# A change to a kernel

A Trainium2 kernel in Tile for eight cores. Each change is traced through the code before it is run; then its result is given, and at the end why.

## The inputs

From the reference program:

~~~python
D_MODEL = 2048
BATCH = 1
SEQ = 256
DEPTH = 1
ATTN_HEADS = 16
ATTN_HEAD_DIM = 128
ATTN_W = ATTN_HEADS * ATTN_HEAD_DIM
SSM_HEADS = 32
SSM_HEAD_DIM = 64
SSM_W = SSM_HEADS * SSM_HEAD_DIM
MIX_W = ATTN_W + SSM_W
SSM_GROUPS = 8
SSM_HEADS_PER_GROUP = SSM_HEADS // SSM_GROUPS
SSM_STATE = 128
CONV_WIDTH = 5
CONV_DIM = SSM_W + 2 * SSM_GROUPS * SSM_STATE
CHUNK = 128
IN_W = 3 * ATTN_W + SSM_W + CONV_DIM + 2 * SSM_HEADS
DILATED_PATTERNS = ((128, 1), (512, 4), (2048, 16))
BLK = 64
NUM_BUCKETS = 32
MAX_DISTANCE = 1024
NEG_INF = -1e30
D_FF = 4 * D_MODEL
EPS = 1e-6
kernel_name = "hybrid_dilated_attn_ssd_block"
_drawn_inputs = setup_float32
def setup_float32(seed: int = 0) -> dict:
    key = jax.random.key(0)
    ks = jax.random.split(key, 20)
    f32 = jnp.float32
    nrm = lambda k, shape, s: jax.random.normal(k, shape, f32) * s
    dt0 = jnp.exp(jax.random.uniform(ks[8], (DEPTH, 2, SSM_HEADS), f32,
                                     math.log(1e-3), math.log(1e-1)))
    return {
        "x": nrm(ks[0], (BATCH, SEQ, D_MODEL), 1.0),
        "norm_mix_g": 1.0 + nrm(ks[1], (DEPTH, D_MODEL), 0.02),
        "w_in": nrm(ks[2], (DEPTH, D_MODEL, IN_W), D_MODEL ** -0.5),
        "q_norm_g": 1.0 + nrm(ks[3], (DEPTH, ATTN_HEAD_DIM), 0.02),
        "k_norm_g": 1.0 + nrm(ks[4], (DEPTH, ATTN_HEAD_DIM), 0.02),
        "rel_bias": nrm(ks[5], (NUM_BUCKETS, ATTN_HEADS), 0.5),
        "conv_w": nrm(ks[6], (DEPTH, CONV_WIDTH, CONV_DIM), CONV_WIDTH ** -0.5),
        "conv_b": nrm(ks[7], (DEPTH, CONV_DIM), 0.01),
        "dt_bias": dt0 + jnp.log(-jnp.expm1(-dt0)),
        "a_log": jnp.log(jax.random.uniform(ks[9], (DEPTH, 2, SSM_HEADS), f32, 1.0, 16.0)),
        "d_skip": 1.0 + nrm(ks[10], (DEPTH, SSM_HEADS), 0.1),
        "ssd_norm_g": 1.0 + nrm(ks[11], (DEPTH, SSM_W), 0.02),
        "w_out": nrm(ks[12], (DEPTH, MIX_W, D_MODEL), MIX_W ** -0.5),
        "norm_mlp_g": 1.0 + nrm(ks[13], (DEPTH, D_MODEL), 0.02),
        "w_up": nrm(ks[14], (DEPTH, D_MODEL, D_FF), D_MODEL ** -0.5),
        "w_down": nrm(ks[15], (DEPTH, D_FF, D_MODEL), D_FF ** -0.5),
    }
def setup_float32(seed=0):
    import zlib
    import numpy as np
    out = dict(_drawn_inputs(seed))
    spreads = {}
    factors = {'norm_mix_g': 2.921,
     'q_norm_g': 8.0,
     'k_norm_g': 8.0,
     'conv_b': 5.512,
     'ssd_norm_g': 4.533,
     'norm_mlp_g': 3.404}
    for name, (base, spread) in spreads.items():
        noise = np.random.default_rng([zlib.crc32(name.encode()), seed]).standard_normal(out[name].shape)
        drawn = base * np.exp(spread * noise) if base else spread * noise
        out[name] = __import__('jax').numpy.asarray(drawn.astype(out[name].dtype))
    for name, factor in factors.items():
        out[name] = (out[name] * factor).astype(out[name].dtype)
    return out
def setup_inputs():
    return {k: jnp.asarray(v).astype(jnp.bfloat16) for k, v in setup_float32(0).items()}
~~~

## The kernel

This version passes the check below.

~~~python
import math
import numpy as np
import ml_dtypes
import concourse.bass as bass
import concourse.tile as tile
from concourse import mybir
BF = mybir.dt.bfloat16
F32 = mybir.dt.float32
AL = mybir.AluOpType
AF = mybir.ActivationFunctionType
AX = mybir.AxisListType
FR = mybir.dt.float32r
EPS = 1e-6
GROUPS = [list(range(8))]
def input_shard_spec():
    c = ("core_a", "core_b", "hbm")
    return {
        "rel_bias": (None, c),
        "dt_bias": (None, None, c),
        "a_log": (None, None, c),
        "d_skip": (None, c),
        "ssd_norm_g": (None, c),
        "norm_mlp_g": (None, c),
        "w_out": (None, None, c),
        "w_up": (None, None, c),
        "w_down": (None, None, c),
    }
def _consts():
    i = np.arange(128)
    eye = np.eye(128, dtype=np.float32)
    rev = eye[::-1]
    up = (i[:, None] <= i[None, :]).astype(np.float32)
    lo = (i[:, None] >= i[None, :]).astype(np.float32)
    one = np.ones((128, 128), np.float32)
    mats = [up, one, lo]
    big = np.concatenate(mats, axis=1).astype(ml_dtypes.bfloat16)
    eye = np.concatenate([eye, rev], axis=1)
    d = np.arange(512) - 255
    nb, max_exact = 16, 8
    n = np.abs(d)
    nf = np.maximum(n, 1).astype(np.float32)
    large = max_exact + (np.log(nf / np.float32(max_exact)) / np.float32(math.log(1024 / max_exact))
                         * np.float32(nb - max_exact)).astype(np.int32)
    large = np.minimum(large, nb - 1)
    bucket = (d > 0) * nb + np.where(n < max_exact, n, large)
    onehot = (np.arange(32)[:, None] == bucket[None, :]).astype(np.float32)
    mult = (n <= 64).astype(np.int64) + (d % 4 == 0) + (d % 16 == 0)
    logc = np.where(mult > 0, np.log(np.maximum(mult, 1)), -1e30).astype(np.float32)
    hi = logc.astype(ml_dtypes.bfloat16).astype(np.float32)
    lo_ = np.where(mult > 0, logc - hi, 0.0)
    onehot = np.concatenate([onehot, hi[None], lo_[None]]).astype(ml_dtypes.bfloat16)
    return eye.astype(ml_dtypes.bfloat16), big, onehot
def kernel(tc, ins, outs):
    nc = tc.nc
    eye_np, big_np, onehot_np = _consts()
    eye_d = nc.inline_tensor(eye_np, name="ceye")
    big_d = nc.inline_tensor(big_np, name="cbig")
    onehot_d = nc.inline_tensor(onehot_np, name="conehot")
    x, w_in = ins["x"], ins["w_in"]
    out = outs[0]
    with (
        tc.sbuf_pool(name="sb", bufs=1) as sb,
        tc.psum_pool(name="ps", bufs=8) as pp,
        tc.tile_pool(name="dr", bufs=1, space=bass.MemoryType.DRAM) as dr,
        tc.manual_schedule(engines={mybir.EngineType.PE}),
    ):
        def ps(name, dt=F32):
            return pp.tile([128, 512] if dt == F32 else [128, 1024], dt, name=name, tag="ps")
        def rsqrt(o, i, bias=0.0):
            nc.scalar.activation(o, i, AF.Ln, bias=bias)
            return nc.scalar.activation(o, o, AF.Exp, scale=-0.5)
        def dep(cls, inst, deps):
            for d in deps:
                tc.add_manual_dep(inst.ins, d.ins.name,
                                  mybir.DependencyInfo(cls, mybir.DependencyReason.DATA), reason="order")
            return inst
        def after(inst, *deps):
            return dep(mybir.DependencyClass.Sync, inst, deps)
        def behind(inst, *deps):
            return dep(mybir.DependencyClass.NoSync, inst, deps)
        nc.scalar.preload_act_table_set("natural_log_exp_and_others")
        eps = sb.tile([128, 1], F32, name="eps")
        nc.vector.memset(eps[:], EPS)
        warm = sb.tile([128, 512], BF, name="warm", tag="ysq")
        nc.vector.memset(warm[:], 0.0)
        xt = sb.tile([128, 2, 2048], BF, name="xt", tag="xt")
        def xload(q, g):
            q.dma_start(out=xt[:, :, g * 512:(g + 1) * 512],
                        in_=x[0, :, g * 512:(g + 1) * 512].rearrange("(t p) c -> p t c", p=128))
        xload(nc.sync, 0)
        xload(nc.sync, 1)
        eyes = sb.tile([128, 256], BF, name="eyes")
        nc.scalar.dma_start(out=eyes[:], in_=eye_d[:, :])
        ident, rev = eyes[:, 0:128], eyes[:, 128:256]
        grow = sb.tile([16, 128], BF, name="grow")
        nc.scalar.dma_start(out=grow[:], in_=ins["norm_mix_g"][0, :].rearrange("(r c) -> r c", c=128))
        xload(nc.scalar, 2)
        xload(nc.scalar, 3)
        relb = sb.tile([34, 2], BF, name="relb")
        nc.vector.memset(relb[32:34, :], 1.0)
        nc.scalar.dma_start(out=relb[0:32, :], in_=ins["rel_bias"][:, :])
        onehot = sb.tile([34, 512], BF, name="onehot", tag="oh")
        nc.scalar.dma_start(out=onehot[:], in_=onehot_d[:, :])
        pid = nc.sync.partition_id()
        pidg = nc.gpsimd.partition_id()
        wqk = sb.tile([128, 2, 16, 256], BF, name="wqk", tag="wqk")
        wq, wk = wqk[:, 0], wqk[:, 1]
        wct = sb.tile([128, 16, 512], BF, name="wc", tag="wc")
        wc = wct[:]
        wB = sb.tile([128, 2, 16, 256], BF, name="wB", tag="wB")
        wv, wz = wB[:, 0], wB[:, 1]
        wdt = sb.tile([128, 16, 8], BF, name="wdt")
        def wload(dst, start, n, i, kk=8):
            nc.sync.dma_start(
                out=dst[:, i * kk:(i + 1) * kk, :],
                in_=w_in[0, i * kk * 128:(i + 1) * kk * 128, bass.ds(start, n)].rearrange("(k p) c -> p k c", p=128))
        wload(wq, pid * 256, 256, 0, 4)
        wload(wq, pid * 256, 256, 1, 4)
        wload(wk, pid * 256 + 2048, 256, 0)
        wload(wq, pid * 256, 256, 1)
        wload(wk, pid * 256 + 2048, 256, 1)
        for i in range(2):
            wload(wc[:, :, 0:256], pid * 256 + 8192, 256, i)
        for d in range(2):
            nc.sync.dma_start(out=wdt[:, :, 4 * d:4 * d + 4],
                              in_=w_in[0, :, bass.ds(pid * 4 + 12288 + 32 * d, 4)].rearrange("(k p) c -> p k c", p=128))
        for i in range(2):
            wload(wc[:, :, 256:384], pid * 128 + 10240, 128, i)
            wload(wc[:, :, 384:512], pid * 128 + 11264, 128, i)
        prow = sb.tile([4, 128], BF, name="prow")
        nc.sync.dma_start(out=prow[0:2, :], in_=ins["norm_mlp_g"][0, :].rearrange("(r c) -> r c", c=128))
        nc.sync.dma_start(out=prow[2:4, :], in_=ins["ssd_norm_g"][0, :].rearrange("(r c) -> r c", c=128))
        dsk = sb.tile([128, 4], BF, name="dsk")
        nc.sync.dma_start(out=dsk[:], in_=ins["d_skip"][0:1, :].to_broadcast([128, 4]))
        for i in range(2):
            wload(wz, pid * 256 + 6144, 256, i)
        for i in range(2):
            wload(wv, pid * 256 + 4096, 256, i)
        crow = sb.tile([20, 128], BF, name="crow")
        for c in range(4):
            off = [0, 128, 2048, 3072][c]
            step = 256 if c < 2 else 128
            nc.gpsimd.dma_start(out=crow[c * 5:5 + c * 5, :],
                                in_=ins["conv_w"][0, :, bass.ds(pidg * step + off, 128)])
        dtb = sb.tile([128, 8], BF, name="dtb")
        nc.gpsimd.dma_start(out=dtb[:], in_=ins["dt_bias"][0:1].rearrange("o d h -> o (d h)").to_broadcast([128, 8]))
        alog = sb.tile([128, 8], BF, name="alog")
        nc.gpsimd.dma_start(out=alog[:], in_=ins["a_log"][0:1].rearrange("o d h -> o (d h)").to_broadcast([128, 8]))
        gqk = sb.tile([2, 128], BF, name="gqk")
        nc.gpsimd.dma_start(out=gqk[0:1, :], in_=ins["q_norm_g"][:, :])
        nc.gpsimd.dma_start(out=gqk[1:2, :], in_=ins["k_norm_g"][:, :])
        cst = sb.tile([128, 384], BF, name="cst")
        nc.gpsimd.dma_start(out=cst[:], in_=big_d[:, :])
        U, ones, L_ = [cst[:, i * 128:(i + 1) * 128] for i in range(3)]
        wo = sb.tile([128, 32, 256], BF, name="wo")
        for i in (2, 3, 0, 1):
            nc.sync.dma_start(out=wo[:, i * 8:(i + 1) * 8, :],
                              in_=ins["w_out"][0, i * 1024:(i + 1) * 1024, :].rearrange("(k p) c -> p k c", p=128))
        wu = sb.tile([128, 16, 1024], BF, name="wu")
        wuv = wu[:].rearrange("p (r c) n -> c p r n", c=2)
        wus = ins["w_up"][0].rearrange("(r c p) n -> c p r n", c=2, p=128)
        def load_up(c, i):
            return nc.sync.dma_start(out=wuv[c, :, i * 2:(i + 1) * 2, :], in_=wus[c, :, i * 2:(i + 1) * 2, :])
        for i in range(4):
            load_up(i // 4, i % 4)
        uplate = [lambda i=i: load_up(1, i) for i in range(4)]
        onesrow = sb.tile([1, 256], BF, name="onesrow")
        nc.vector.memset(onesrow[:], 0.5)
        o256 = sb.tile([128, 128], BF, name="o256")
        nc.vector.memset(o256[:], 1.0 / 256.0)
        onesr = sb.tile([128, 128], FR, name="onesr")
        nc.gpsimd.tensor_scalar(onesr[:], o256[:], 256.0, None, AL.mult)
        xp = sb.tile([128, 4, 260], BF, name="xp")
        nc.vector.memset(xp[:, :, 0:2], 0.0)
        nc.vector.memset(xp[:, :, 258:260], 0.0)
        wm_ps = ps("wm_ps")
        for i in range(8):
            nc.tensor.matmul(wm_ps[:], lhsT=warm[:, 0:128], rhs=warm[:], start=True, stop=True)
        gT_ps = ps("gT_ps", BF)
        nc.tensor.transpose(gT_ps[:, 0:16], grow[:], ident[0:16, 0:16])
        gT = sb.tile([128, 16], F32, name="gT")
        nc.vector.tensor_copy(gT[:], gT_ps[:, 0:16])
        hT = sb.tile([128, 16, 256], BF, name="hT")
        ha = hv = None
        def xtr(kg):
            nonlocal ha, hv
            tp = [ps(f"xT{kg}{e}", BF) for e in range(2)]
            for j in range(4):
                k = kg * 4 + j
                for t in range(2):
                    o = (j // 2) * 256 + t * 128
                    nc.tensor.transpose(tp[j % 2][:, o:o + 128], xt[:, t, k * 128:(k + 1) * 128], ident)
            for j in range(4):
                k = kg * 4 + j
                src = tp[j % 2][:, (j // 2) * 256:(j // 2) * 256 + 256]
                if j % 2 == 0:
                    hv = nc.vector.tensor_scalar(hT[:, k, :], src, gT[:, k:k + 1], None, AL.mult)
                else:
                    ha = nc.scalar.activation(hT[:, k, :], src, AF.Copy, scale=gT[:, k:k + 1])
        q_ps, k_ps = ps("q_ps"), ps("k_ps")
        def qkproj(o, w, k0):
            for k in range(k0, k0 + 8):
                for t in range(2):
                    nc.tensor.matmul(o[:, t * 256:(t + 1) * 256], lhsT=hT[:, k, t * 128:(t + 1) * 128], rhs=w[:, k, :],
                                     start=(k == 0 and t == 0), stop=(k == 15 and t == 1))
        xtr(0)
        xtr(1)
        qkproj(q_ps, wq, 0)
        xtr(2)
        xtr(3)
        qkproj(k_ps, wk, 0)
        rb_ps = ps("rb_ps")
        nc.tensor.matmul(rb_ps[0:2, :], lhsT=relb[:], rhs=onehot[:], start=True, stop=True)
        rbt = sb.tile([2, 512], FR, name="rbt", tag="zt")
        nc.vector.tensor_copy(rbt[:], rb_ps[0:2, :])
        rbd = dr.tile([2, 512], FR, name="rbd")
        nc.gpsimd.dma_start(out=rbd[:], in_=rbt[:])
        cbr = sb.tile([1, 512], BF, name="cbr")
        nc.gpsimd.dma_start(out=cbr[:, 256:384], in_=ins["conv_b"][0:1, bass.ds(pidg * 128 + 2048, 128)])
        nc.gpsimd.dma_start(out=cbr[:, 384:512], in_=ins["conv_b"][0:1, bass.ds(pidg * 128 + 3072, 128)])
        nc.gpsimd.dma_start(out=cbr[:, 0:256], in_=ins["conv_b"][0:1, bass.ds(pidg * 256, 256)])
        xown = sb.tile([128, 2, 256], BF, name="xown")
        xo = nc.gpsimd.dma_start(out=xown[:], in_=x[0, :, bass.ds(pidg * 256, 256)].rearrange("(t p) c -> p t c", p=128))
        revr = sb.tile([128, 128], FR, name="revr")
        nc.gpsimd.tensor_copy(revr[:], rev)
        identf = sb.tile([128, 128], F32, name="identf")
        nc.gpsimd.tensor_copy(identf[:], ident)
        cT_ps = ps("cT_ps", BF)
        nc.tensor.transpose(cT_ps[:, 0:20], crow[:], ident[0:20, 0:20])
        cT = sb.tile([128, 20], F32, name="cT")
        behind(nc.vector.tensor_copy(cT[:], cT_ps[:, 0:20]), hv)
        diagw = sb.tile([128, 20, 128], BF, name="diagw")
        for i in range(20):
            dgi = behind(nc.gpsimd.tensor_scalar(diagw[:, i, :], ident, cT[:, i:i + 1], 0.5, AL.mult, AL.mult), xo)
        R = sb.tile([128, 2, 384], FR, name="R", tag="R")
        src = rbd[:]
        win = bass.AP(tensor=src.tensor, offset=src.offset, ap=[[1, 128], [512, 2], [1, 384]])
        behind(nc.gpsimd.dma_start(out=R[:], in_=win), dgi)
        junk = sb.tile([128, 2, 2048], BF, name="junk", tag="M")
        ssx = sb.tile([128, 2], F32, name="ssx")
        behind(nc.scalar.activation(junk[:, 0], xt[:, 0, :], AF.Square, accum_out=ssx[:, 0:1]), ha)
        behind(nc.vector.scalar_tensor_tensor(junk[:, 1], xt[:, 1, :], 1.0, xt[:, 1, :], AL.mult, AL.mult, accum_out=ssx[:, 1:2]), hv)
        ms1 = sb.tile([128, 2], F32, name="ms1")
        nc.vector.tensor_scalar(ms1[:], ssx[:], 1.0 / 2048.0, EPS, AL.mult, AL.add)
        s1 = sb.tile([128, 2], F32, name="s1")
        rsqrt(s1[:], ms1[:])
        em1 = sb.tile([128, 2], F32, name="em1")
        nc.vector.tensor_scalar(em1[:], ms1[:], EPS, None, AL.mult)
        dg = sb.tile([128, 2, 128], FR, name="dg")
        for t in range(2):
            nc.vector.tensor_scalar(dg[:, t, :], ident, s1[:, t:t + 1], None, AL.mult)
        Abc = sb.tile([128, 8], F32, name="Abc")
        behind(nc.scalar.activation(Abc[:], alog[:], AF.Exp), ha)
        behind(nc.vector.tensor_scalar(Abc[:], Abc[:], -1.0, None, AL.mult), hv)
        qkproj(q_ps, wq, 8)
        qkproj(k_ps, wk, 8)
        dt_ps = ps("dt_ps")
        s1bc_ps = ps("s1bc_ps")
        nc.tensor.matmul(s1bc_ps[:, 0:256], lhsT=onesr[:], rhs=dg[:].rearrange("p a b -> p (a b)"), start=True, stop=True)
        s1bc = sb.tile([128, 256], F32, name="s1bc")
        nc.vector.tensor_copy(s1bc[:], s1bc_ps[:, 0:256])
        qn = sb.tile([128, 2, 4, 128], F32, name="qn", tag="E")
        sq = sb.tile([128, 2, 4, 128], BF, name="sq", tag="t4")
        ssq = sb.tile([128, 2, 4], F32, name="ssq")
        rs = sb.tile([128, 2, 4], F32, name="rs")
        for t in range(2):
            for i in range(2):
                o = t * 256 + i * 128
                nc.scalar.activation(sq[:, t, i, :], q_ps[:, o:o + 128], AF.Square, accum_out=ssq[:, t, i:i + 1])
                nc.scalar.activation(sq[:, t, 2 + i, :], k_ps[:, o:o + 128], AF.Square, accum_out=ssq[:, t, 2 + i:3 + i])
        nc.vector.scalar_tensor_tensor(rs[:], ssq[:], 1.0 / 128.0, em1[:].unsqueeze(2).to_broadcast([128, 2, 4]), AL.mult, AL.add)
        ri = rsqrt(rs[:].rearrange("p a b -> p (a b)"), rs[:].rearrange("p a b -> p (a b)"))
        for t in range(2):
            nc.vector.tensor_tensor(qn[:, t, 0:2, :], q_ps[:, t * 256:(t + 1) * 256].rearrange("p (a b) -> p a b", a=2),
                                    rs[:, t, 0:2].unsqueeze(2).to_broadcast([128, 2, 128]), AL.mult)
            for i in range(2):
                o = t * 256 + i * 128
                nc.scalar.activation(qn[:, t, 2 + i, :], k_ps[:, o:o + 128], AF.Copy, scale=rs[:, t, 2 + i:3 + i])
        pT = sb.tile([128, 4], F32, name="pT")
        MLPG, SSDG = 0, 2
        gqT = sb.tile([128, 2], F32, name="gqT")
        qg = sb.tile([128, 1], F32, name="qg")
        dskh = sb.tile([128, 2], F32, name="dskh")
        for hh in range(2):
            pr = slice(hh * 64, hh * 64 + 64)
            nc.gpsimd.tensor_copy(dskh[pr, :], dsk[pr, :].rearrange("p (c h) -> p h c", h=2)[:, hh])
        dgd = sb.tile([128, 2, 128], BF, name="dgd")
        for c in range(2):
            nc.gpsimd.tensor_scalar(dgd[:, c, :], ident, dskh[:, c:c + 1], None, AL.mult)
        xc = sb.tile([128, 4, 256], BF, name="xc")
        def silu(o, i, name):
            e = sb.tile([128, 512], F32, name=name, tag="th")
            ti = nc.scalar.activation(e[:], i, AF.Tanh)
            nc.vector.scalar_tensor_tensor(o, e[:], 1.0, i, AL.add, AL.mult)
            return ti
        def proj(g, mid=None):
            pj = ps(f"xbc_ps{g}")
            for cc in range(2):
                if cc and mid:
                    mid()
                c = g * 2 + cc
                for k in range(16):
                    nc.tensor.matmul(pj[:, cc * 256:(cc + 1) * 256], lhsT=wc[:, k, c * 128:(c + 1) * 128], rhs=hT[:, k, :],
                                     start=(k == 0), stop=(k == 15))
            nc.vector.tensor_tensor(xp[:, g * 2:g * 2 + 2, 2:258], pj[:].rearrange("p (a b) -> p a b", a=2),
                                    s1bc[:].unsqueeze(1).to_broadcast([128, 2, 256]), AL.mult)
        def conv(g):
            cv = ps(f"cv_ps{g}")
            for cc in range(2):
                c = g * 2 + cc
                o = cv[:, cc * 256:(cc + 1) * 256]
                nc.tensor.matmul(o, lhsT=cbr[:, c * 128:(c + 1) * 128], rhs=onesrow[:], start=True, stop=False)
                for j in range(5):
                    nc.tensor.matmul(o, lhsT=diagw[:, c * 5 + j, :], rhs=xp[:, c, j:j + 256], start=False, stop=(j == 4))
            silu(xc[:, g * 2:g * 2 + 2, :].rearrange("p a b -> p (a b)"), cv[:], f"e{g}")
        def dtproj():
            for t in range(2):
                for k in range(16):
                    nc.tensor.matmul(dt_ps[:, t * 8:t * 8 + 8], lhsT=hT[:, k, t * 128:(t + 1) * 128], rhs=wdt[:, k, :], start=(k == 0), stop=(k == 15))
        proj(0, dtproj)
        dtt = sb.tile([128, 2, 8], F32, name="dtt")
        for t in range(2):
            nc.vector.scalar_tensor_tensor(dtt[:, t, :], dt_ps[:, t * 8:t * 8 + 8], s1[:, t:t + 1], dtb[:], AL.mult, AL.add)
        dta = sb.tile([128, 2, 8], F32, name="dta")
        nc.vector.scalar_tensor_tensor(dta[:], dtt[:], -1.0, dtt[:], AL.mult, AL.max)
        nc.scalar.activation(dta[:], dta[:], AF.Exp, scale=-1.0)
        nc.scalar.activation(dta[:], dta[:], AF.Ln, bias=1.0)
        dt = sb.tile([128, 2, 8], F32, name="dt")
        nc.vector.scalar_tensor_tensor(dt[:], dtt[:], 0.0, dta[:], AL.max, AL.add)
        av = sb.tile([128, 2, 8], F32, name="av")
        ahl = sb.tile([128, 2, 2, 8], BF, name="ahl")
        nc.vector.tensor_tensor(av[:], dt[:], Abc[:].unsqueeze(1).to_broadcast([128, 2, 8]), AL.mult)
        nc.vector.tensor_copy(ahl[:, 0, :, :], av[:])
        nc.vector.tensor_tensor(ahl[:, 1, :, :], av[:], ahl[:, 0, :, :], AL.subtract)
        lnd = sb.tile([128, 2, 8], F32, name="lnd")
        nc.vector.tensor_scalar(lnd[:], dt[:], 1e-30, None, AL.max)
        li = nc.scalar.activation(lnd[:], lnd[:], AF.Ln)
        behind(nc.scalar.preload_act_table_set("exp_and_others"), li, ri)
        gq_ps = ps("gq_ps", BF)
        nc.tensor.transpose(gq_ps[:, 0:2], gqk[:], ident[0:2, 0:2])
        nc.vector.tensor_copy(gqT[:], gq_ps[:, 0:2])
        nc.vector.tensor_scalar(qg[:], gqT[:, 0:1], 1.0 / math.sqrt(128.0), None, AL.mult)
        cs_ps = ps("cs_ps")
        def cum(o, lt, t, c0):
            for hl in range(2):
                nc.tensor.matmul(o, lhsT=lt, rhs=ahl[:, hl, t, c0:c0 + 4], start=(hl == 0), stop=(hl == 1))
        for t in range(2):
            cum(cs_ps[:, t * 8:t * 8 + 4], U, t, 0)
            cum(cs_ps[:, t * 8 + 4:t * 8 + 8], L_, t, 4)
        cum(cs_ps[:, 16:20], ones, 0, 0)
        cum(cs_ps[:, 20:24], ones, 1, 4)
        bd = sb.tile([128, 2, 8], F32, name="bd")
        nc.vector.tensor_tensor(bd[:].rearrange("p a b -> p (a b)"), lnd[:].rearrange("p a b -> p (a b)"), cs_ps[:, 0:16], AL.subtract)
        ncs = sb.tile([128, 2, 8], F32, name="ncs")
        nc.vector.tensor_scalar(ncs[:].rearrange("p a b -> p (a b)"), cs_ps[:, 0:16], -1.0, None, AL.mult)
        bo = sb.tile([128, 2, 4], F32, name="bo")
        nc.vector.tensor_tensor(bo[:, 0, :], cs_ps[:, 16:20], bd[:, 0, 0:4], AL.add)
        nc.vector.tensor_tensor(bo[:, 1, :], cs_ps[:, 20:24], bd[:, 1, 4:8], AL.add)
        E = sb.tile([128, 2, 4, 256], BF, name="E")
        D = sb.tile([128, 2, 4, 128], F32, name="D", tag="t4")
        W = sb.tile([128, 2, 4, 128], BF, name="W")
        Wt = sb.tile([128, 4, 128], BF, name="Wt")
        for s in range(2):
            def wmul(o, m, d):
                nc.gpsimd.tensor_tensor(o, m.unsqueeze(1).to_broadcast([128, 4, 128]),
                                        dt[:, s, d * 4:d * 4 + 4].unsqueeze(2).to_broadcast([128, 4, 128]), AL.mult)
            wmul(W[:, s], U, 0)
            wmul(Wt[:], L_, 1)
            nc.gpsimd.tensor_tensor(W[:, s], W[:, s], Wt[:], AL.add)
        dec = {}
        def decay(t, d):
            o = dec[t, d] = ps(f"dec{t}{d}")
            for h in range(4):
                for hl in range(2):
                    nc.tensor.matmul(o[:, h * 128:(h + 1) * 128], lhsT=ahl[:, hl, t, d * 4 + h:d * 4 + h + 1].to_broadcast([128, 128]),
                                     rhs=L_ if d else U, start=(hl == 0), stop=(hl == 1))
        def expo(s):
            lb = 1 - s
            for h in range(4):
                eo = nc.scalar.activation(E[:, s, h, lb * 128:(lb + 1) * 128], dec[lb, s][:, h * 128:(h + 1) * 128], AF.Exp, bias=bo[:, s, h:h + 1])
            return eo
        def expd(t):
            t1 = sb.tile([128, 4, 128], F32, name=f"t1{t}", tag="t1d")
            for h in range(4):
                hb = slice(h * 128, h * 128 + 128)
                nc.scalar.activation(t1[:, h, :], dec[t, 1][:, hb], AF.Identity, bias=ncs[:, t, 4 + h:5 + h])
                nc.vector.scalar_tensor_tensor(D[:, t, h, :], dec[t, 0][:, hb], ncs[:, t, h:h + 1], t1[:, h, :], AL.add, AL.min)
            nc.scalar.activation(E[:, t, :, t * 128:(t + 1) * 128], D[:, t], AF.Exp)
            nc.gpsimd.tensor_tensor(E[:, t, :, t * 128:(t + 1) * 128], E[:, t, :, t * 128:(t + 1) * 128], W[:, t], AL.mult)
        for t, d in ((0, 0), (0, 1), (1, 0), (1, 1)):
            decay(t, d)
        conv(0)
        expd(0)
        expd(1)
        expo(0)
        eo = expo(1)
        proj(1)
        z_ps = ps("z_ps")
        def zproj(c):
            for k in range(16):
                nc.tensor.matmul(z_ps[:, c * 256:(c + 1) * 256], lhsT=wz[:, k, c * 128:(c + 1) * 128], rhs=hT[:, k, :],
                                 start=(k == 0), stop=(k == 15))
        zproj(0)
        pT_ps = ps("pT_ps", BF)
        nc.tensor.transpose(pT_ps[:, 0:4], prow[:], ident[0:4, 0:4])
        nc.vector.tensor_copy(pT[:], pT_ps[:, 0:4])
        conv(1)
        xs_ps = ps("xs_ps", BF)
        for s in range(2):
            for c in range(2):
                nc.tensor.transpose(xs_ps[:, s * 256 + c * 128:s * 256 + c * 128 + 128], xc[:, c, s * 128:(s + 1) * 128], ident)
        xs = sb.tile([128, 2, 256], BF, name="xs", tag="xs")
        nc.vector.tensor_copy(xs[:].rearrange("p a b -> p (a b)"), xs_ps[:, 0:512])
        zproj(1)
        z = sb.tile([128, 2, 256], F32, name="z", tag="z")
        zf = z[:].rearrange("p a b -> p (a b)")
        nc.vector.scalar_tensor_tensor(z[:], z_ps[:].rearrange("p (a b) -> p a b", a=2), 0.5,
                                       s1bc[:].unsqueeze(1).to_broadcast([128, 2, 256]), AL.mult, AL.mult)
        ez = sb.tile([128, 512], F32, name="ez", tag="th")
        zi = nc.scalar.activation(ez[:], zf, AF.Tanh)
        late = sb.tile([128, 16, 256], BF, name="late", tag="wc")
        M = late[:, 0:8, :].rearrange("p (s h) l -> p s h l", s=2)
        cb_ps = ps("cb_ps")
        cbs = sb.tile([128, 2, 256], BF, name="cbs")
        for s in range(2):
            nc.tensor.matmul(cb_ps[:, s * 256:(s + 1) * 256], lhsT=xc[:, 2, s * 128:(s + 1) * 128], rhs=xc[:, 3, :], start=True, stop=True)
        ci = nc.scalar.activation(cbs[:].rearrange("p a b -> p (a b)"), cb_ps[:], AF.Copy)
        qkT = sb.tile([128, 4, 256], FR, name="qkT", tag="t1")
        for g in range(2):
            qkT_ps = ps(f"qkT_ps{g}")
            for i in range(2):
                for t in range(2):
                    nc.tensor.transpose(qkT_ps[:, i * 256 + t * 128:i * 256 + t * 128 + 128], qn[:, t, g * 2 + i, :], identf[:])
            o = qkT[:, g * 2:g * 2 + 2, :].rearrange("p a b -> p (a b)")
            if g == 0:
                qe = nc.scalar.activation(o, qkT_ps[:], AF.Copy, scale=qg[:])
            else:
                qe = nc.scalar.activation(o, qkT_ps[:], AF.Copy, scale=gqT[:, 1:2])
            behind(qe, eo, zi, ci)
        pre6 = behind(nc.scalar.preload_act_table_set("natural_log_exp_and_others"), zi, ci, qe)
        for s in range(2):
            nc.vector.tensor_tensor(M[:, s], E[:, s], cbs[:, s, :].unsqueeze(1).to_broadcast([128, 4, 256]), AL.mult)
        nc.vector.scalar_tensor_tensor(zf, ez[:], 1.0, zf, AL.add, AL.mult)
        v_ps = ps("v_ps")
        vv = sb.tile([128, 2, 256], BF, name="vv")
        def vproj(t, k0=0, k1=16):
            for k in range(k0, k1):
                nc.tensor.matmul(v_ps[:, t * 256:(t + 1) * 256], lhsT=hT[:, k, t * 128:(t + 1) * 128], rhs=wv[:, k, :],
                                 start=(k == 0), stop=(k == 15))
        vproj(0, 0, 8)
        y_ps = ps("y_ps")
        for h in range(4):
            o = y_ps[(h % 2) * 64:(h % 2) * 64 + 64, (h // 2) * 256:(h // 2) * 256 + 256]
            for s in range(2):
                nc.tensor.matmul(o, lhsT=xs[:, s, h * 64:(h + 1) * 64], rhs=M[:, s, h, :], start=(s == 0), stop=False)
            nc.tensor.matmul(o, lhsT=dgd[:, h // 2, (h % 2) * 64:(h % 2) * 64 + 64], rhs=xc[:, h // 2, :], start=False, stop=True)
        y = sb.tile([128, 2, 256], F32, name="y", tag="y")
        nc.vector.tensor_tensor(y[:].rearrange("p a b -> p (a b)"), y_ps[:], zf, AL.mult)
        ysq = sb.tile([128, 2, 256], BF, name="ysq", tag="ysq")
        behind(nc.scalar.activation(ysq[:], y[:], AF.Square), pre6)
        yn_ps = ps("yn_ps")
        rst = sb.tile([128, 256], F32, name="rst")
        mixS = sb.tile([128, 512], BF, name="mixS")
        gA = sb.tile([128, 8, 512], BF, name="gA")
        gS = sb.tile([128, 8, 512], BF, name="gS")
        gX = [sb.tile([128, 8, 256], BF, name=f"gX{c}") for c in range(2)]
        gQ = sb.tile([128, 8, 2], F32, name="gQ")
        gH01 = sb.tile([128, 2, 8, 512], BF, name="gH01", tag="wqk")
        gH2 = sb.tile([128, 8, 512], BF, name="gH2", tag="xt")
        gH3 = sb.tile([128, 8, 512], BF, name="gH3", tag="M")
        gH = [gH01[:, 0], gH01[:, 1], gH2[:], gH3[:]]
        half = [slice(0, 256), slice(256, 512)]
        gO = [gA[:, :, half[t]] for t in range(2)]
        shared = [gA[:], gS[:], gX[0][:], gX[1][:], gQ[:], gH01[:], gH2[:], gH3[:]]
        with tc.collective(replica_groups=GROUPS, shared_outs=shared, sems=15) as cc:
            used = iter(range(15))
            def gather(dst, src):
                i = next(used)
                inc = cc.remote_dma_broadcast_einops(dst, src, remote_sem=cc.sems[i], repeat="R p f -> S p R f")
                cc.wait_inc(cc.sems[i], inc, acquire=[dst])
            P = sb.tile([128, 2, 2, 256], BF, name="P", tag="P")
            nmx = sb.tile([128, 4], F32, name="nmx")
            den = sb.tile([128, 4], F32, name="den")
            rden = sb.tile([128, 4], F32, name="rden")
            vproj(0, 8, 16)
            s_pss = [ps(f"s_ps{h}") for h in range(2)]
            for h in range(2):
                s_ps = s_pss[h]
                for qb in range(2):
                    o = s_ps[:, qb * 256:(qb + 1) * 256]
                    nc.tensor.matmul(o, lhsT=qkT[:, h, qb * 128:(qb + 1) * 128], rhs=qkT[:, 2 + h, :], start=True, stop=False)
                    ro = 128 - qb * 128
                    nc.tensor.matmul(o, lhsT=revr[:], rhs=R[:, h, ro:ro + 256], start=False, stop=True)
            for c in range(2):
                nc.tensor.matmul(yn_ps[:, 0:256], lhsT=o256[:], rhs=ysq[:, c, :], start=(c == 0), stop=(c == 1))
            ri2 = rsqrt(rst[:], yn_ps[:, 0:256], eps[:])
            for c in range(2):
                nc.vector.scalar_tensor_tensor(mixS[:, half[c]], y[:, c, :], pT[:, SSDG + c:SSDG + 1 + c], rst[:], AL.mult, AL.mult)
                for q in ((half[1],) if c else (slice(0, 128), slice(128, 256))):
                    gather(gS[:, :, q], mixS[:, q])
            vproj(1)
            for h in range(2):
                s_ps = s_pss[h]
                nc.vector.tensor_reduce(nmx[:, h * 2:h * 2 + 2], s_ps[:].rearrange("p (a b) -> p a b", a=2), AX.X, AL.max, negate=True)
                for qb in range(2):
                    i = h * 2 + qb
                    pe = nc.scalar.activation(P[:, h, qb, :], s_ps[:, qb * 256:(qb + 1) * 256], AF.Exp, bias=nmx[:, i:i + 1], accum_out=den[:, i:i + 1])
                    behind(pe, ri2)
                nc.vector.reciprocal(rden[:, h * 2:h * 2 + 2], den[:, h * 2:h * 2 + 2])
                for qb in range(2):
                    i = h * 2 + qb
                    nc.vector.tensor_scalar(P[:, h, qb, :], P[:, h, qb, :], rden[:, i:i + 1], None, AL.mult)
            PT = sb.tile([128, 2, 2, 256], BF, name="PT")
            wk_ps = ps("wk_ps")
            def keep_warm(n):
                for _ in range(n):
                    nc.tensor.matmul(wk_ps[:, 0:384], lhsT=ident, rhs=cst[:], start=True, stop=True)
            keep_warm(4)
            for h in range(2):
                pt_ps = ps(f"pt_ps{h}", BF)
                for kb in range(2):
                    for qb in range(2):
                        o = kb * 256 + qb * 128
                        nc.tensor.transpose(pt_ps[:, o:o + 128], P[:, h, qb, kb * 128:(kb + 1) * 128], ident)
                nc.vector.tensor_copy(PT[:, h].rearrange("p a b -> p (a b)"), pt_ps[:, 0:512])
                if h == 0:
                    keep_warm(4)
            for t in range(2):
                nc.scalar.activation(vv[:, t, :], v_ps[:, t * 256:(t + 1) * 256], AF.Copy, scale=s1[:, t:t + 1])
            o_ps = ps("o_ps")
            mixA = sb.tile([128, 512], BF, name="mixA")
            def pv(h):
                for kb in range(2):
                    nc.tensor.matmul(o_ps[:, half[h]], lhsT=vv[:, kb, h * 128:(h + 1) * 128], rhs=PT[:, h, kb, :],
                                     start=(kb == 0), stop=(kb == 1))
                ma = nc.scalar.activation(mixA[:, half[h]], o_ps[:, half[h]], AF.Copy)
                gather(gA[:, :, half[h]], mixA[:, half[h]])
                return ma
            x2_ps = [ps(f"x2_ps{c}") for c in range(2)]
            def xinit(c):
                for t in range(2):
                    nc.tensor.matmul(x2_ps[c][:, t * 128:(t + 1) * 128], lhsT=xown[:, t, c * 128:(c + 1) * 128], rhs=ident, start=(t == 0), stop=False)
            xinit(0)
            xinit(1)
            pv(0)
            wd01 = sb.tile([128, 2, 2, 8, 256], BF, name="wd01", tag="wB")
            wd = [wd01[:, 0], wd01[:, 1]]
            wds = ins["w_down"][0].rearrange("(r i m p) n -> i m p r n", r=8, i=4, m=2)
            def load_down(i, m):
                return nc.sync.dma_start(out=wd[i][:, m], in_=wds[i, m])
            def outp(c, w0, g, hh, last=False):
                for r in range(8):
                    nc.tensor.matmul(x2_ps[c][:, 0:256], lhsT=wo[:, w0 + r * 2 + hh, c * 128:(c + 1) * 128], rhs=g[:, r, half[hh]],
                                     start=False, stop=(last and r == 7))
            def outs0(c, t):
                q = slice(t * 128, t * 128 + 128)
                for r in range(8):
                    nc.tensor.matmul(x2_ps[c][:, q], lhsT=wo[:, 16 + r * 2, c * 128:(c + 1) * 128], rhs=gS[:, r, q], start=False, stop=False)
            outs0(0, 0)
            outs0(1, 0)
            ma = pv(1)
            for w in uplate[:2]:
                after(w(), ma)
            outs0(0, 1)
            outs0(1, 1)
            x2T = sb.tile([128, 2, 256], BF, name="x2T")
            x2g = sb.tile([128, 2, 256], BF, name="x2g")
            x2s = sb.tile([128, 2, 256], BF, name="x2s")
            for c in range(2):
                outp(c, 16, gS, 1)
                outp(c, 0, gA, 0)
                outp(c, 0, gA, 1, last=True)
                o = x2_ps[c][:, 0:256]
                xg = nc.vector.tensor_scalar(x2g[:, c, :], o, pT[:, MLPG + c:MLPG + 1 + c], None, AL.mult)
                gather(gX[c][:], x2g[:, c, :])
                if c == 0:
                    after(uplate[2](), xg)
                nc.scalar.activation(x2s[:, c, :], o, AF.Square)
                nc.vector.tensor_copy(x2T[:, c, :], o)
            wd23 = sb.tile([128, 2, 2, 8, 256], BF, name="wd23", tag="wo")
            wd += [wd23[:, 0], wd23[:, 1]]
            after(uplate[3](), xg)
            for i, m in ((0, 0), (0, 1), (1, 0), (1, 1), (2, 0), (2, 1)):
                after(load_down(i, m), xg)
            act = late[:, 8:16, :]
            up_ps = [ps(f"up_ps{i}") for i in range(4)]
            def upmm(c, r, m):
                kt = r * 2 + c
                nc.tensor.matmul(up_ps[m // 2][:, (m % 2) * 256:(m % 2) * 256 + 256], lhsT=wu[:, kt, m * 128:(m + 1) * 128],
                                 rhs=gX[c][:, r, :], start=(kt == 0 and m % 2 == 0), stop=(kt == 15 and m % 2 == 1))
            for r in range(8):
                for m in range(8):
                    upmm(0, r, m)
                if r == 3:
                    sx_ps = ps("sx_ps")
                    for t in range(2):
                        for c in range(2):
                            nc.tensor.matmul(sx_ps[:, t:t + 1], lhsT=x2s[:, c, t * 128:(t + 1) * 128], rhs=ones[:, 0:1], start=(c == 0), stop=(c == 1))
                    sxo = sb.tile([128, 2], F32, name="sxo")
                    nc.vector.tensor_copy(sxo[:], sx_ps[:, 0:2])
                    xk_ps = ps("xk_ps", BF)
                    for t in range(2):
                        for c in range(2):
                            nc.tensor.transpose(xk_ps[:, t * 256 + c * 128:t * 256 + c * 128 + 128], x2T[:, c, t * 128:(t + 1) * 128], ident)
                    x2k = sb.tile([128, 2, 256], BF, name="x2k", tag="oh")
                    nc.scalar.activation(x2k[:].rearrange("p a b -> p (a b)"), xk_ps[:, 0:512], AF.Copy)
            for i in range(4):
                for r in range(8):
                    for mm in range(2):
                        upmm(1, r, i * 2 + mm)
                rl = sb.tile([128, 512], F32, name=f"rl{i}", tag="z" if i % 2 else "th")
                nc.scalar.activation(rl[:], up_ps[i][:], AF.Relu)
                av_ = act[:, i * 2:i * 2 + 2, :].rearrange("p a b -> p (a b)")
                ai = nc.vector.scalar_tensor_tensor(av_, up_ps[i][:], 0.0, rl[:], AL.max, AL.mult)
                gather(gH[i], av_)
                if i == 0:
                    gather(gQ[:], sxo[:])
                if i == 1:
                    for m in range(2):
                        after(load_down(3, m), ai)
            ssum = sb.tile([128, 2], F32, name="ssum")
            nc.vector.tensor_reduce(ssum[:], gQ[:].rearrange("p r t -> p t r"), AX.X, AL.add)
            s2 = sb.tile([128, 2], F32, name="s2")
            nc.vector.tensor_scalar(ssum[:], ssum[:], 1.0 / 2048.0, EPS, AL.mult, AL.add)
            nc.vector.reciprocal(s2[:], ssum[:])
            dn_ps = [ps(f"dn_ps{t}") for t in range(2)]
            dn_b = ps("dn_b")
            def dn(t, c0, c1):
                return dn_b[:, c0:c1] if t == 1 and c0 == 128 else dn_ps[t][:, c0:c1]
            def down(i, t, r0=0, r1=8, cols=((0, 256),)):
                for r in range(r0, r1):
                    for m in range(2):
                        for c0, c1 in cols:
                            nc.tensor.matmul(dn(t, c0, c1), lhsT=gH[i][:, r, m * 256 + t * 128:m * 256 + t * 128 + 128], rhs=wd[i][:, m, r, c0:c1],
                                             start=(i == 0 and r == 0 and m == 0), stop=(i == 3 and r == 7 and m == 1))
            def final(t, c0, c1):
                fo = sb.tile([128, c1 - c0], BF, name=f"fo{t}{c0}")
                fi = nc.vector.scalar_tensor_tensor(fo[:], dn(t, c0, c1), s2[:, t:t + 1], x2k[:, t, c0:c1], AL.mult, AL.add)
                gather(gO[t][:, :, c0:c1], fo[:])
                return fi
            def store(t):
                return nc.sync.dma_start(out=out[0, t * 128:(t + 1) * 128, :].rearrange("p (r f) -> p r f", r=8), in_=gO[t])
            two = ((0, 128), (128, 256))
            down(0, 0)
            down(0, 1, cols=two)
            down(1, 0)
            down(1, 1, cols=two)
            down(2, 0)
            down(2, 1, 0, 4, cols=two)
            down(3, 0)
            final(0, 0, 256)
            down(2, 1, 4, 8, cols=two)
            down(3, 1, cols=two[:1])
            final(1, 0, 128)
            down(3, 1, cols=two[1:])
            last = final(1, 128, 256)
            after(store(0), last)
            store(1)
~~~

## The check

Each version is built for the chip and then run in the instruction-level simulator with its race detector on. The run must end, and the outputs must be finite and agree with the reference within bounds. A version can fail by a data race, a semaphore race, a deadlock, NaN or inf, wrong values, a read of memory that it has not written, or a refusal by the build. The simulator fills memory that was never written with NaN and refuses most reads of bytes that still belong to an earlier tile. Tile gives a tile its slot at its first write; tiles of one tag take their slots in the order in which the code first writes them, while other ready work may be reordered; a deadlock over slots is found when the kernel is built.

## Change 1, to the kernel above

~~~diff
--- before.py
+++ after.py
@@ -312,7 +312,7 @@
                 nc.tensor.matmul(o, lhsT=cbr[:, c * 128:(c + 1) * 128], rhs=onesrow[:], start=True, stop=False)
                 for j in range(5):
                     nc.tensor.matmul(o, lhsT=diagw[:, c * 5 + j, :], rhs=xp[:, c, j:j + 256], start=False, stop=(j == 4))
-            silu(xc[:, g * 2:g * 2 + 2, :].rearrange("p a b -> p (a b)"), cv[:], f"e{g}")
+            return silu(xc[:, g * 2:g * 2 + 2, :].rearrange("p a b -> p (a b)"), cv[:], f"e{g}")
         def dtproj():
             for t in range(2):
                 for k in range(16):
@@ -404,7 +404,7 @@
         pT_ps = ps("pT_ps", BF)
         nc.tensor.transpose(pT_ps[:, 0:4], prow[:], ident[0:4, 0:4])
         nc.vector.tensor_copy(pT[:], pT_ps[:, 0:4])
-        conv(1)
+        behind(conv(1), eo)
         xs_ps = ps("xs_ps", BF)
         for s in range(2):
             for c in range(2):
~~~

### Trace

1. Hunk one: `conv(g)` now returns the value of `silu(...)`, which is `ti`, the Tanh activation on the Scalar engine. Hunk two: `conv(1)` becomes `behind(conv(1), eo)`, so a NoSync edge is recorded from `eo` to that Tanh. No buffer, PSUM bank, semaphore, tag, shape or index changes.

2. Return value. `silu` runs `ti = nc.scalar.activation(e[:], i, AF.Tanh)`, then the Vector multiply, then `return ti`. `ti` is a builder result of the same kind as `eo`, which `expo` returns from `nc.scalar.activation(E[:, s, h, ...], ..., AF.Exp, ...)`. `dep` uses `inst.ins` and `d.ins.name`; existing calls such as `behind(qe, eo, zi, ci)` use both fields on activation results. The call `conv(0)` discards its value, which is harmless.

3. Is `eo` bound and earlier? The order is `conv(0)`, `expd(0)`, `expd(1)`, `expo(0)`, `eo = expo(1)`, `proj(1)`, `z_ps`, `zproj(0)`, the `pT` transpose, then `conv(1)`. `eo` is the last of expo(1), h = 3: it reads `dec[0, 1]` columns 384 to 511 and `bo[:, 1, 3:4]`, and writes `E[:, 1, 3, 0:128]`. The edge runs from an earlier traced instruction to a later one.

4. Could the edge close a cycle? `eo` needs `dec[0,1]` (PE decay, issued before conv(0)), `bo` (Vector from `cs_ps` and `bd`) and an E slot. The Tanh e1 needs `cv_ps1`, made by PE from `diagw`, `cbr`, and `xp[:, 2:4]`, which `proj(1)` fills. Nothing that `eo` waits on comes after conv(1) in the code. The remaining suspicion is slots.

5. PSUM slots, tag "ps", 8 buffers. Counting in order of first write: wm, gT, xT00, xT01, xT10, xT11, q, xT20, xT21, xT30, xT31, k, rb, cT, s1bc, xbc0, dt, gq, cs, dec00, dec01, dec10, dec11, cv0, xbc1, z, pT, cv1. Does cv1 or an earlier tile on the manually ordered PE need a slot that only a reader after e1 frees? From cs on, live tiles could be cs, four dec, cv0, xbc1, z: eight. The next, pT, needs one of these released. cs frees after `bo`; dec00 and dec10 after `expd` and `expo(1)`/`expo(0)` reads; cv0 after its silu. None of these readers is behind e1, so pT and cv1 can get slots.

6. Is a dec tile held by `eo` needed by PE before cv1? dec01 is read by `expd(0)`'s Identity and by `expo(1)` (lb = 0, s = 1). Its release waits on `eo`. If PE needs that bank for cv1 then `eo` is already before e1; otherwise `eo` has all its inputs anyway. Either way `eo` completes without e1.

7. SBUF tag "th", bufs = 1: e0, e1, ez, then rl0 and rl2. e1 needs e0's release, which follows e0's Vector read. Could `eo` wait on anything in "th"? Its output is the untagged `E` (own slot by name "E"); tag "E" is also given to `qn`. So `E` shares the slot of `qn`, if the default tag equals the name.

8. That matters: `qn` tag "E" is read by the transposes `qkT_ps`, which come after `conv(1)` in the PE order. If `E` waited for qn's release, then `eo` would wait on PE transposes after conv(1), while `qkT` evacuation has `behind(qe, eo, zi, ci)`; the transposes of `qkT_ps0` alone need xs_ps and cb_ps, which depend on e1. But `M` (from E) feeds only later work, and the tile `sb.tile([128, 2, 4, 256], BF, name="E")` carries `name="E"` without a tag, as `qn` carries `tag="E"`. Under one shared slot the kernel before the change would already stall: `behind(qe, eo, ...)` on g = 0 is not circular, since qe waits on eo, and eo on the transposes of both groups only.

9. Correction to step 8: with a shared slot, the unchanged kernel also has a chain. `expd` writes E after qn's last transpose (PE, after cb_ps); cb_ps needs a PSUM slot, and the dec tiles hold four of the eight until `expd` and `expo` read them. Live at pT would be dec00, dec01, dec10, dec11, z, cv0 or xbc1 and so on.

10. Running that: expd(0)'s `t1` and D reads need no E, but `t1` and D for both t free only half of dec readers; `expo` reads dec01 and dec10 into E. The releases of dec00 and dec11 do not need E, so two banks stay held by dec01 and dec10, and six serve pT, cv1, xs, cb and both `qkT_ps` tiles. Before the change e1 could run ahead of `eo`, and PE reached the transposes.

11. Is the slot truly shared? The default tag here is `E`, which is both the name and the variable name; `qn` is 2·4·128·4 = 4096 bytes and `E` is 2·4·256·2 = 4096 bytes per partition. `bufs=1`, and `qn` is first written earlier. `wd23` with `tag="wo"` reuses untagged `wo` the same way.

12. After the change: e1 waits for `eo`; `eo` writes E and waits for qn's release; the release waits for the `qkT_ps1` transposes; PE, in written order, puts those after the `xs_ps` transposes of `xc` and the `cb_ps` matmuls on `xc[:, 2]` and `xc[:, 3]`; `xc[:, 2:4]` is written by the Vector operation that reads e1. The circle closes.

13. Weighing: operands, spaces and names hold; the cycle of step 12 exists on every schedule, since PE order is manual and the slot is single. The forecast is a deadlock found when the kernel is built.

Verdict before the run: it deadlocks (chance of passing: 4 in 100).

### Result

The version deadlocked.

~~~text
concourse.bass_interp.DeadlockException: Deadlock detected!
Tile E_526 (needed by I-614, InstActivation from kernel.py::380) is waiting for a slot of tag 'E' (without tag= or offset=, a tile's tag is its name) of pool 'sb' (bufs=1); all of that tag's slots are held by qn_387.
If the tiles on a line above must be live at the same time, raise bufs= for their tag or give some of them another tag.
Core 0, ins I-598, InstTensorTensor from kernel.py::389 deadlocked waiting for instruction I-597, InstActivation from kernel.py::388 to complete in instruction I-598
Core 0, ins I-609, InstTensorTensor from kernel.py::389 deadlocked waiting for instruction I-608, InstActivation from kernel.py::388 to complete in instruction I-609
Core 0, ins I-611, InstActivation from kernel.py::380 deadlocked waiting for instruction I-610, InstActivation from kernel.py::380 to start in instruction I-611
Core 0, ins I-612, InstActivation from kernel.py::380 deadlocked waiting for instruction I-610, InstActivation from kernel.py::380 to start in instruction I-612
Core 0, ins I-616, InstActivation from kernel.py::380 deadlocked waiting for instruction I-
~~~

## Trying a fix

Step 12 found it: `E_526`, needed by I-614 (line 380, in `expo(1)`), waits for tag 'E', which `qn_387` holds. A repair must free `E` from `qn` without more SBUF; tag "M" idles between `junk` and `gH3`. The printed message is cut.

~~~diff
--- before.py
+++ after.py
@@ -260,5 +260,5 @@
         s1bc = sb.tile([128, 256], F32, name="s1bc")
         nc.vector.tensor_copy(s1bc[:], s1bc_ps[:, 0:256])
-        qn = sb.tile([128, 2, 4, 128], F32, name="qn", tag="E")
+        qn = sb.tile([128, 2, 4, 128], F32, name="qn", tag="M")
         sq = sb.tile([128, 2, 4, 128], BF, name="sq", tag="t4")
         ssq = sb.tile([128, 2, 4], F32, name="ssq")
~~~

`E` becomes the only tile of its tag, so `eo` waits on nothing behind the Tanh. The 4096 bytes of `qn` fit in the 8192 of tag "M". `junk` is finished before `ssx`, `em1` and `rs` allow `qn`. `gH3` comes after the `qkT_ps` transposes, which precede the collective. The total of SBUF stays equal. The remaining risks are peers' writes into `gH3`, which must respect the later release, and a hidden order cycle; both look small. Chance of passing: 90 in 100.

The patched version passed the check.

The run confirms that the build orders every instruction once `qn` leaves tag 'E'; it was not run on a chip. The patch cures the fault and keeps the added edge. It gives up the early release of the slot that `gH3` takes, now held until the `qkT_ps` transposes. That a repair "must free `E` from `qn`" is too strong: issuing those transposes before `conv(1)` is another place, untested.

## Why change 1 failed

A tile gets its slot at its first write, and only once the last accesses to the slot's earlier tile are done; the message states that a tile without `tag=` or `offset=` uses its name. Before the change nothing made the Tanh of `conv(1)` wait for `eo`. It could run first, and PE, in its written order, reached the transposes that release `qn`.

On a chip. The build stops while the instructions are being ordered, so no program exists and nothing reaches a chip.

The trace in hindsight. The forecast was right, and by the true cause. Step 12 decided it, resting on the shared slot found in steps 7 and 11.

Step 4 is false: "Nothing that `eo` waits on comes after conv(1) in the code." The `qkT_ps` transposes that release `qn` come after it. Step 6 is false in "`eo` completes without e1"; its slot needs PE work that reads what e1 feeds. Step 8 corrects both only implicitly.

Step 8 is false in "the kernel before the change would already stall", as that kernel passes. Step 10 gives the reason: "e1 could run ahead of `eo`".

Step 5 is false in "None of these readers is behind e1": `expo(0)` reads dec10 into `E`, whose slot waits for the `qkT_ps` transposes. It also gives dec00 an `expo` reader, which it does not have. The tiles cs, cv0, dec00 and dec11 are released without `E`, so pT and cv1 still get slots.

Step 8 is also false in saying that xs_ps depends on e1: its transposes read `xc[:, 0:2]`, which the first `silu` writes. Between those two, only cb_ps reads what e1 feeds.

The message settles the doubt about the default tag. The patched version keeps the edge and passes, so the edge closes a ring only together with the shared slot.

To carry over. When an ordering edge is added after an instruction, check what that instruction's output tile needs to get its slot: if a tile of the same tag is still to be read by later work on a manually ordered engine, the edge may close a ring.
